# A change to a kernel

A Trainium2 kernel in raw Bass. Each change is traced through the code before it is run; then its result is given, and at the end why.

## The inputs

From the reference program:

~~~python
D_MODEL = 1024
BATCH = 1
SEQ = 256
DEPTH = 2
MEM_TOKENS = 256
GRID_W = 64
A_HEADS = 4
A_HEAD_DIM = D_MODEL // 8
A_WIDTH = A_HEADS * A_HEAD_DIM
A_CONV = 5
A_CHUNK = 128
B_HEADS = 8
B_HEAD_DIM = D_MODEL // 16
B_WIDTH = B_HEADS * B_HEAD_DIM
NA_ROWS = 8
NA_COLS = 16
C_HEADS = 8
C_HEAD_DIM = D_MODEL // 16
C_WIDTH = C_HEADS * 2 * C_HEAD_DIM
Q_BLOCK = 128
X_HEADS = 4
X_HEAD_DIM = D_MODEL // X_HEADS
FFN_HIDDEN = -(-8 * D_MODEL // (3 * 256)) * 256
ROPE_THETA = 10000.0
LN_EPS = 1e-5
DEEPNORM_ALPHA = (2 * DEPTH) ** 0.25
DEEPNORM_BETA = (8 * DEPTH) ** -0.25
N_EVEN = (DEPTH + 1) // 2
N_ODD = DEPTH // 2
EVEN_IN = 4 * A_WIDTH + 4 * A_HEADS + 3 * B_WIDTH
STATE_NEG = -1e30
MEM_LEN = 256
BLOCK_Q = 128
H_A = 8
DH_A = 64
DC_A = 128
H_IDX = 8
DH_IDX = 64
TOPK_MAX = 256
H_SB = 8
DH_SB = 64
C_CONV = 512
CONV_W = 3
W_A = H_A * DH_A
W_SB = H_SB * DH_SB
W_BRANCH = 512
N_BRANCH = 3
H_X = 4
DH_X = 128
D_FF = 2816
N_BUCKETS = 32
MAX_DISTANCE = 128
N_LN = 4
def setup_inputs(seed=0):
    out = dict(first_inputs(seed))
    for name, value in second_inputs(seed + 1).items():
        if name != "x":
            out[name + "_2"] = value
    return out
def setup_inputs(seed=0):
    import zlib
    import numpy as np
    out = dict(_drawn_inputs(seed))
    spreads = {}
    factors = {'even_rpb': 8.0,
     'odd_lambda': 6.864,
     'odd_subln_g': 7.336,
     'b_gate_2': 8.0,
     'kv_norm_g_2': 8.0,
     'rel_bias_2': 8.0}
    for name, (base, spread) in spreads.items():
        noise = np.random.default_rng([zlib.crc32(name.encode()), seed]).standard_normal(out[name].shape)
        drawn = base * np.exp(spread * noise) if base else spread * noise
        out[name] = __import__('jax').numpy.asarray(drawn.astype(out[name].dtype))
    for name, factor in factors.items():
        out[name] = (out[name] * factor).astype(out[name].dtype)
    return out
~~~

## The kernel

This version passes the check below. Parts that the changes do not touch are left out, as marked.

~~~python
from contextlib import ExitStack
import numpy as np
import concourse.bass as bass
from concourse import mybir
F32 = mybir.dt.float32
F32R = mybir.dt.float32r
ALU = mybir.AluOpType
ACT = mybir.ActivationFunctionType
AX = mybir.AxisListType.X
P = 128
D = 1024
KC = D // P
S = 256
TB = S // P
TILE = 2048
# ... lines 16 to 21 stand in the diff
LAM_INIT = 0.8 - 0.6 * float(np.exp(-0.3))
TOPK = 64
FOUND = -3e38
BUCKETS = 32
ROWS = {"even_conv_w": 0, "b_gate_2": 40, "conv_w_2": 88, "kv_norm_g_2": 112, "odd_subln_g": 114}
N_ROWS = 115
CONST = {}
# ... lines 29 to 40 left out
    qc, kc = (i % 64)[:, None], (np.arange(S) % 64)[None, :]
# ... lines 42 to 70 left out
def program(nc, ctx, A, out, LAST=14):
    def sb(name, shape, dt=F32, on=None):
        return (on or ctx).enter_context(nc.sbuf_tensor(name, shape, dt))
    def sem(name):
# ... lines 75 to 88 stand in the diff
    wh = sb("wh", [P, PARTS, TILE], F32R)
    wl = sb("wl", [P, PARTS, TILE], F32R)
    gb = sb("gb", [P, 2, D])
    ident = sb("ident", [P, P])
    ones = sb("ones", [P, P])
    st = ExitStack()
# ... lines 95 to 104 left out
    nmax = sb("nmax", [P, 2, 4])
# ... lines 106 to 123 stand in the diff
    qkT = sb("qkT", [P, KC, S], F32, st)
# ... lines 125 to 139 left out
    boneh = sb("boneh", [P, 512], F32, st)
    brel0 = sb("brel0", [BUCKETS, 8], F32, st)
    rpad = sb("rpad", [64, 2, 7, P], F32, st)
    st.close()
    st = ExitStack()
# ... lines 145 to 147 left out
    st = ExitStack()
# ... lines 149 to 152 left out
    dv = sb("dv", [P, TB, D], F32, st)
# ... lines 154 to 159 left out
    st = ExitStack()
# ... lines 161 to 164 left out
    ikT = sb("ikT", [P, S], F32, st)
    ckn = sb("ckn", [P, TB, P], F32, st)
    ckT = sb("ckT", [P, S], F32, st)
    iw = sb("iw", [P, TB, 8], F32, st)
# ... lines 169 to 171 left out
    vs = sb("vs", [P, TB, 512], F32, st)
# ... lines 173 to 185 left out
    qsT = z[:, 0, :].rearrange("p (c s) -> p c s", c=4)
# ... lines 187 to 192 stand in the diff
    bank_free = [sem(f"bank_free{b}") for b in range(8)]
# ... lines 194 to 196 left out
    def sig(name):
        if name not in named:
# ... lines 199 to 207 stand in the diff
    turn = {"acc": 0, "work": 0}
    halves = {}
    def result(name):
        b, n, _, _ = where[name]
        return ps[b], b, n
    SUB = []
    for layer in range(2):
        for kind in (("even", "odd")[layer], "cross", "ffn"):
            SUB.append((kind, 1, layer, 0))
    for layer in range(2):
        for kind, which in (("ffn", 0), ("merge", 0), ("cross", 0), ("ffn", 1)):
# ... lines 219 to 225 left out
    def ffn_weights(block_no, layer, which):
        if block_no == 1:
            return A["ffn_w_gu"][layer], A["ffn_w_down"][layer]
        return A["ffn_w_in_2"][layer, which], A["ffn_w_out_2"][layer, which]
    def norm_of(j):
        kind, blk, layer, which = SUB[j]
# ... lines 232 to 239 left out
    def cross_after(j):
        return j + 1 < LAST and SUB[j + 1][0] == "cross"
    def part_of(n, low):
# ... lines 243 to 251 stand in the diff
        b, _, _, freed = where[half_names[n - 1]] if in_banks[n - 1] else (None,) * 4
        if in_banks[n - 1]:
            eng.wait_ge(bank_free[b], freed)
# ... lines 255 to 258 left out
    def _(pe):
        owed = [0]
        counted = [0]
        def mm(o, a, b, start, stop, full=None, transpose=False):
# ... lines 263 to 269 stand in the diff
                counted[0] += owed[0]
                owed[0] = 0
        def take(name, ring="work", frees=1):
            b = turn[ring] % 4 + (4 if ring == "work" else 0)
            turn[ring] += 1
            if given[b]:
                pe.wait_ge(bank_free[b], given[b])
            given[b] += frees
            uses[b] += 1
            assert name not in where, name
            where[name] = [b, uses[b], 0, given[b]]
            return ps[b]
# ... lines 282 to 299 stand in the diff
            mm(o, ah, bh, False, last, full)
        def parts(name, in_bank=True):
            halves[name] = len(halves)
            half_names.append(name)
            copies.append((copies[-1] if copies else 0) + (not in_bank))
            in_banks.append(in_bank)
        def await_parts(n=None):
            await_halves(pe, len(halves) if n is None else n)
        def proj_T(name, pieces, nk, sh, sl, k0=0, ring="work", frees=1):
            h, l = weights(pieces, nk)
            o = take(name, ring, frees)
            for m in range(2):
                for k in range(nk):
                    c = slice(m * P, m * P + P)
                    three(o[:, m * S:m * S + S], h[:, k, c], l[:, k, c], sh[:, k0 + k, :], sl[:, k0 + k, :],
                          k == 0, k == nk - 1, name if m == 1 and k == nk - 1 else None)
            owed[0] += 1
        def proj_N(names, W, c0, width, k_total, sh, sl, steps=None, ring="work"):
# ... lines 318 to 332 left out
        def to_T(name, src, ring="work"):
# ... lines 334 to 337 left out
        def x_to_T(i, blocks=range(TB)):
# ... lines 339 to 353 left out
        def y_tile(j, W, half, k0, kc):
# ... lines 355 to 368 stand in the diff
        def y_step(j, W, half, k0, kc, sh, sl):
# ... lines 370 to 373 left out
        def out_proj(j, W, kc, sh, sl, need=None, steps=None):
# ... lines 375 to 402 stand in the diff
            tok = slice(t * P, t * P + P)
            width = h.shape[-1]
# ... lines 405 to 446 stand in the diff
            proj_T(("bgate", l_, n, i), [A["w_mix_in_2"][l_][:, c0:c0 + S]], KC, xh, xl)
        def conv_tile(l_, i):
            what, c0 = (("cc", 3272), ("ch", 3784), ("cb", 2760))[i % 3]
# ... lines 450 to 456 left out
        def cross_kv(j):
            _, blk, layer, _ = SUB[j]
            _, _, wkv, _, c = cross_of(blk, layer)
            await_parts()
            for n in range(2 * c):
                proj_T(("xk", j, n), [wkv[:, n * S:n * S + S]], KC, mh, ml)
            for half in range(c):
                for k0 in (0, 4):
                    if k0 and half == c - 1:
# ... lines 466 to 471 stand in the diff
            o = take(name)
# ... lines 473 to 476 left out
        def cross(j):
            _, blk, layer, _ = SUB[j]
            _, wq, _, wo, c = cross_of(blk, layer)
            await_parts()
# ... lines 481 to 486 left out
            for t in range(4 + 3):
# ... lines 488 to 499 left out
                if c == 2 and t == 5:
                    await_parts(base + 2)
# ... lines 502 to 513 left out
            out_proj(j, wo, 4 * c, oh, ol, steps=steps[c - 1:], need=lambda k: await_parts(base + k // c))
        def ffn(j):
# ... lines 516 to 534 stand in the diff
            h, l = weights([W[:, 2048:2064]], KC)
            o = take("gates")
            for t in range(TB):
                for k in range(KC):
                    tok = slice(t * P, t * P + P)
# ... lines 540 to 542 left out
            for n in range(4):
                proj_T(("aqk", n), [W[:, n * S:n * S + S]], KC, xh, xl)
                if n == 0:
                    pe.wait_ge(sig("rows_loaded"), 16 * 5)
                    o = take("cols")
# ... lines 548 to 557 stand in the diff
                proj_T(("bq", n), [W[:, 2064 + n * S:2064 + n * S + S]], KC, xh, xl)
# ... lines 559 to 655 left out
        def heads_out(name, u, v_of, p_of, ring="acc"):
# ... lines 657 to 662 left out
        def odd(j):
# ... lines 664 to 690 left out
            for t in range(8 + 3):
# ... lines 692 to 709 left out
                if t >= 3:
                    u = t - 3
                    await_read(("T", unit[0] + u), ("dv", 0, u // 4), ("dv", 1, u // 4))
# ... lines 713 to 720 left out
            await_parts()
# ... lines 722 to 725 left out
            await_parts()
            out_proj(j, wo, KC, oh, ol, steps=[(0, 4), (1, 4)])
# ... lines 728 to 747 stand in the diff
                mm(o[:, t * P:t * P + P], ckn[:, t, :], ident[:, :], True, True, ("ckT", l_) if t == 1 else None,
                   transpose=True)
            await_read(("ik", l_), ("iq", l_, 0), ("iq", l_, 1))
# ... lines 751 to 762 left out
            await_read(*[(what, l_, n) for what in ("qs", "ks") for n in range(2)])
            pe.wait_ge(sig("merge_loaded"), 32 * (l_ + 1))
            for pair in range(4 + 1):
# ... lines 766 to 771 left out
                if pair:
                    await_read(("vs", l_, 0), ("vs", l_, 1))
# ... lines 774 to 826 left out
            for n in range(4):
                for pos, i in enumerate(BRANCHES):
                    if 3 * n + pos >= 8:
                        gate_tile(l_, 3 * n + pos)
                    if n == 0:
                        await_parts(base if i == 0 else stick_parts)
# ... lines 833 to 835 left out
            await_parts(base + 2)
            y_step(j, wo, 0, 0, KC, oh, ol)
            y_step(j, wo, 1, 0, KC, oh, ol)
            await_parts()
# ... lines 840 to 846 left out
        for j, (kind, _, _, _) in enumerate(SUB[:LAST]):
            program_of[kind](j)
    raw_done = []
    for n, (pieces, _, _, _, _) in enumerate(weight_tiles):
        raw_done.append(16 * len(pieces) + (raw_done[n - RAW] if n >= RAW else 0))
    def raw_tile(n):
        _, nk, w, _, _ = weight_tiles[n]
        return raw[:, n % RAW, 0:nk * w]
    @block.scalar
    def _(act):
# ... lines 857 to 860 left out
        def split_to(n):
            while tile[0] <= min(n, len(weight_tiles) - 1):
# ... lines 863 to 874 stand in the diff
            act.wait_ge(bank_full[b], n)
            return ps[b]
        def await_read(name):
            act.wait_ge(bank_free[where[name][0]], where[name][3])
        def free(name, ins):
            ins.then_inc(bank_free[where[name][0]], 1)
# ... lines 881 to 884 left out
        def high(name, dst, src):
            assert halves[name] == high_no[0], name
            high_no[0] += 1
            act.activation(dst, src, ACT.Copy).then_inc(sig("part_high"), 1)
        def wait(name, n):
            act.wait_ge(sig(name), n)
        def quad(ap):
            return ap.rearrange("p (c s) -> p c s", c=4)
        def two(ap):
            return ap.rearrange("p (c s) -> p c s", c=2)
# ... lines 895 to 907 stand in the diff
                    x_to_T(j + 1, [t])
        def out_proj(j):
            if cross_after(j):
                for t in range(TB):
                    for half in range(2):
                        name = ("memT", j + 1, t, half)
                        high(name, mh[:, half * 4:half * 4 + 4, t * P:t * P + P], quad(get(name)[:, :]))
            norm(j)
            if cross_after(j):
                c = cross_of(SUB[j + 1][1], 0)[4]
                for n in range(2 * c):
                    name = ("xk", j + 1, n)
                    o = get(name)
                    free(name, act.activation(xk[:, 2 * n:2 * n + 2, :], two(o[:, :]), ACT.Copy))
                x_to_T(j + 1)
        def exps(g, src, dst, k0=0):
# ... lines 924 to 932 left out
        def softmax(n_units, biased, after, beside=None):
            for t in range(n_units + 3):
# ... lines 935 to 938 left out
# ... lines 939 to 945 stand in the diff
# ... lines 946 to 975 left out
        def ffn(j):
# ... lines 977 to 995 stand in the diff
# ... lines 996 to 998 left out
                free(("aqk", n),
                       act.activation(cpad[:, 2 * n:2 * n + 2, 2:2 + S], two(o[:, :]), ACT.Copy))
# ... lines 1001 to 1009 stand in the diff
# ... lines 1010 to 1019 left out
            act.activation(qkT[:, :, :], qkT[:, :, :], ACT.Silu).then_inc(sig("silu_done"), 1)
# ... lines 1021 to 1038 left out
            for t in range(TB):
                for d in range(2):
                    name = ("ST", d, t)
                    o = get(name)
                    free(name, act.activation(smT[:, d, t, :, :], quad(o[:, :]), ACT.Copy))
# ... lines 1044 to 1050 stand in the diff
                if u % 2:
# ... lines 1052 to 1091 left out
                        free(("S", g, c), exps(g, src, (prob, logit)[t % 2][:, c, :], k0=2 * c))
# ... lines 1093 to 1137 left out
        def merge(j):
            l_ = SUB[j][2]
# ... lines 1140 to 1151 stand in the diff
                    wait("scored", 8 * l_ + u - 1)
# ... lines 1153 to 1219 left out
        for j, (kind, _, _, _) in enumerate(SUB[:LAST]):
            program_of[kind](j)
    @block.vector
    def _(dve):
# ... lines 1224 to 1228 left out
        def split_to(n):
            while tile[0] <= min(n, len(weight_tiles) - 1):
                t = tile[0]
# ... lines 1232 to 1244 stand in the diff
            dve.wait_ge(bank_full[b], n)
            return ps[b]
        def free(name, ins):
            ins.then_inc(bank_free[where[name][0]], 1)
        def await_read(name):
            dve.wait_ge(bank_free[where[name][0]], where[name][3])
        def wait(name, n):
            dve.wait_ge(sig(name), n)
# ... lines 1253 to 1256 left out
        def low(name, dst, src, hi, from_bank=True):
            assert halves[name] == low_no[0], name
            low_no[0] += 1
            wait("part_high", low_no[0])
            assert in_banks[low_no[0] - 1] == from_bank, name
            ins = dve.tensor_tensor(dst, src, hi.bitcast(F32), ALU.subtract)
            if from_bank:
                free(name, ins)
            else:
                ins.then_inc(sig("part_low"), 1)
# ... lines 1267 to 1270 left out
        def two(ap):
            return ap.rearrange("p (c s) -> p c s", c=2)
        def along(v, n):
            return v.unsqueeze(2).broadcast_to([P, v.shape[1], n])
        def x_to_T(i, blocks=range(TB)):
# ... lines 1276 to 1282 stand in the diff
            _, _, c = norm_of(j)
# ... lines 1284 to 1292 stand in the diff
            by_block = not cross_after(j) and SUB[j][0] != "ffn"
# ... lines 1294 to 1351 left out
                free(("S", g), dve.tensor_tensor(logit[:, g % 2, :], o[:, :], bias_of(g), ALU.add))
# ... lines 1353 to 1366 left out
        def cross(j):
            c = cross_of(SUB[j][1], 0)[4]
            base = unit[0]
            def after(u):
                name = ("O", base + u)
# ... lines 1372 to 1399 stand in the diff
# ... lines 1400 to 1663 left out
        def merge(j):
            l_ = SUB[j][2]
# ... lines 1666 to 1672 stand in the diff
                o = get(name)
# ... lines 1674 to 1678 left out
            link(dve.reciprocal(cks[:, 0:2], cks[:, 2:4]))
# ... lines 1680 to 1697 stand in the diff
                    ins = dve.scalar_tensor_tensor(score[:, tb, :], prob[:, u % 2, tb * S:tb * S + S],
# ... lines 1699 to 1701 left out
            def choose(tb):
# ... lines 1703 to 1707 left out
# ... lines 1708 to 1714 stand in the diff
# ... lines 1715 to 1787 left out
        for j, (kind, _, _, _) in enumerate(SUB[:LAST]):
            program_of[kind](j)
    @block.gpsimd
    def _(pool):
# ... lines 1792 to 1795 left out
        def await_read(name):
            pool.wait_ge(bank_free[where[name][0]], where[name][3])
# ... lines 1798 to 1804 left out
        def gains(j):
# ... lines 1806 to 1808 left out
            for i, v in enumerate((g, b)):
                pool.dma_start(gb[:, i, :], v.partition_broadcast(P)).then_inc(sig("gains_loaded"), 16)
# ... lines 1811 to 1820 left out
        def even(j):
# ... lines 1822 to 1838 left out
            for pair in range(4):
# ... lines 1840 to 1844 left out
                pool.dma_start(rpb_d[:, pair * 14 * P:(pair + 1) * 14 * P],
# ... lines 1846 to 1854 stand in the diff
# ... lines 1855 to 1859 left out
            for u in range(2, 8):
# ... lines 1861 to 1863 left out
# ... lines 1864 to 1869 stand in the diff
            b, n, _, _ = where[("dv", 1, 0)]
# ... lines 1871 to 1875 left out
# ... lines 1876 to 1882 stand in the diff
            pool.dma_start(uk[:, :, :], A["w_uk_2"][l_].rearrange("(a b) d c -> (b d) a c", b=2))\
                .then_inc(sig("latent_weights"), 16)
            pool.dma_start(uv[:, :, :], A["w_uv_2"][l_].rearrange("h c d -> c h d")).then_inc(sig("latent_weights"), 16)
            pool.memset(zc[:, :, 0:2], 0.0).then_inc(sig("zc_pads"), 1)
            pool.wait_ge(sig("distances_stored"), 16)
# ... lines 1888 to 1924 left out
        for j, (kind, _, _, _) in enumerate(SUB[:LAST]):
# ... lines 1926 to 1930 left out
        c0 = CONST["ident"][0]
        sp.dma_start(ident[:, :], A["consts"][:, c0:c0 + P]).then_inc(sig("ident_loaded"), 16)
        sp.dma_start(x[:, :, :], A["x"][0].rearrange("(t p) d -> p t d", p=P)).then_inc(sig("x_loaded"), 16)
        for t, (pieces, nk, w, _, _) in enumerate(weight_tiles):
# ... lines 1935 to 1961 left out
~~~

## The check

Each version is built for the chip and then run in the instruction-level simulator with its race detector on. The run must end, and the outputs must be finite and agree with the reference within bounds. A version can fail by a data race, a semaphore race, a deadlock, NaN or inf, wrong values, a read of memory that it has not written, or a refusal by the build. The simulator fills memory that was never written with NaN and refuses most reads of bytes that still belong to an earlier tile.

## Change 1, to the kernel above

~~~diff
--- before.py
+++ after.py
@@ -16,6 +16,7 @@
 RAW, PARTS = 3, 3
 FFN = 2816
 HC = FFN // P
+PAIRS = (HC - 4) // 2
 ALPHA = 4.0 ** 0.25
 EPS = 1e-5
 NEG = -1e30
@@ -75,14 +76,16 @@
         return ctx.enter_context(nc.semaphore(name))
     x = sb("x", [P, TB, D])
     z = sb("z", [P, TB, D])
+    sb("gap_xh", [P, 112])
     xh = sb("xh", [P, KC, S], F32R)
     xl = sb("xl", [P, KC, S], F32R)
     st = ExitStack()
-    btab = sb("btab", [P, 8, 512], F32, st)
+    btab = sb("btab", [8, 512], F32, st)
     st.close()
     st = ExitStack()
     gs = sb("gs", [P, 8, 512], F32, st)
     st.close()
+    sb("gap_oh", [P, 16])
     oh = sb("oh", [P, KC, S], F32R)
     ol = sb("ol", [P, KC, S], F32R)
     raw = sb("raw", [P, RAW, TILE])
@@ -106,18 +109,28 @@
     psum_e = sb("psum_e", [P, 2, 4])
     rden = sb("rden", [P, 2, 4])
     st = ExitStack()
+    sb("gap_hh", [P, 48], F32, st)
     hh = sb("hh", [P, HC, S], F32R, st)
     hl = sb("hl", [P, HC, S], F32R, st)
     gate_s = sb("gate_s", [P, 2, 512], F32, st)
     hid = sb("hid", [P, 2, 512], F32, st)
     st.close()
     st = ExitStack()
+    sb("gap_mh", [P, 32], F32, st)
     mh = sb("mh", [P, KC, S], F32R, st)
     ml = sb("ml", [P, KC, S], F32R, st)
     mem_n = sb("mem_n", [P, TB, D], F32, st)
     xq = sb("xq", [P, KC, S], F32, st)
     xk = sb("xk", [P, KC, S], F32, st)
     xv = sb("xv", [P, TB, D], F32, st)
+    st.close()
+    st = ExitStack()
+    sb("gap_em", [P, 32], F32, st)
+    em_h = sb("em_h", [P, TILE], F32R, st)
+    em_l = sb("em_l", [P, TILE], F32R, st)
+    en_h = sb("en_h", [P, TILE], F32R, st)
+    sb("gap_en", [P, 3 * 2048 + 1040], F32, st)
+    en_l = sb("en_l", [P, TILE], F32R, st)
     st.close()
     st = ExitStack()
     ec = sb("ec", [P, 768], F32, st)
@@ -187,6 +200,7 @@
     ksT = z[:, 1, :].rearrange("p (c s) -> p c s", c=4)
     smT = z[:, :, :].rearrange("p a (b h l) -> p a b h l", b=2, h=4)
     rpb_d = nc.dram_tensor("rpb_rows", [64, 8 * 7 * P], F32, kind="Internal").ap()
+    row_d = nc.dram_tensor("bias_row", [8, 512], F32, kind="Internal").ap()
     bias_d = nc.dram_tensor("bias_rows", [P, 8 * 512], F32, kind="Internal").ap()
     ps = [ctx.enter_context(nc.psum_tensor(f"bank{b}", [P, 512], F32)) for b in range(8)]
     bank_full = [sem(f"bank_full{b}") for b in range(8)]
@@ -199,9 +213,9 @@
             named[name] = sem(name)
         return named[name]
     weight_tiles = []
-    held_by = {}
-    ring_tiles = [0]
-    entry_first, entry_tiles = {}, {}
+    ring = []
+    free_after = {}
+    entry_last = {}
     where = {}
     uses = [0] * 8
     given = [0] * 8
@@ -243,9 +257,17 @@
         _, nk, w, slot, _ = weight_tiles[n]
         if slot == "front":
             return (front_h, front_l)[low][:, 0:nk * w]
+        if slot == "side":
+            return (oh, ol)[low][:, :, :].rearrange("p k s -> p (k s)")[:, 0:nk * w]
         if slot == "back":
             return (hh, hl)[low][:, 0:KC, :].rearrange("p k s -> p (k s)")[:, 0:nk * w]
+        if slot == "mem":
+            return (em_h, em_l)[low][:, 0:nk * w]
+        if slot == "note":
+            return (en_h, en_l)[low][:, 0:nk * w]
         return (wh, wl)[low][:, slot, 0:nk * w]
+    def ring_tile(r):
+        return ring[min(r, len(ring) - 1)]
     half_names, copies, in_banks, mem_start = [], [], [], {}
     def await_halves(eng, n):
         eng.wait_ge(sig("part_high"), n)
@@ -263,7 +285,7 @@
             ins = pe.transpose(o, a, b) if transpose else pe.matmul(o, a, b, start=start, stop=stop)
             if full is not None:
                 bank = where[full][0]
-                where[full][2] = min(len(weight_tiles) - 1, counted[0])
+                where[full][2] = min(len(ring) - 1, counted[0])
                 ins.then_inc(bank_full[bank], 1)
             elif owed[0]:
                 ins.then_inc(sig("weights_used"), owed[0])
@@ -282,18 +304,25 @@
         def await_read(*names):
             for name in names:
                 pe.wait_ge(bank_free[where[name][0]], where[name][3])
-        def weights(pieces, nk, slot=None):
+        def order(pieces, nk, slot=None):
             n = len(weight_tiles)
             w = sum(piece.shape[-1] for piece in pieces)
             if slot is None:
-                slot = ring_tiles[0] % PARTS
-                ring_tiles[0] += 1
-            weight_tiles.append((pieces, nk, w, slot, held_by.get(slot)))
-            held_by[slot] = n
+                before = len(ring) - PARTS + 1
+                slot = len(ring) % PARTS
+                ring.append(n)
+            else:
+                before = free_after.get(slot, 0)
+            weight_tiles.append((pieces, nk, w, slot, before))
+            return n
+        def arrived(n):
+            _, nk, _, _, _ = weight_tiles[n]
             pe.wait_ge(sig("w_high"), n + 1)
             pe.wait_ge(sig("w_low"), n + 1)
             return (part_of(n, 0).rearrange("p (k c) -> p k c", k=nk),
                     part_of(n, 1).rearrange("p (k c) -> p k c", k=nk))
+        def weights(pieces, nk):
+            return arrived(order(pieces, nk))
         def three(o, ah, al, bh, bl, first, last, full=None):
             mm(o, ah, bl, first, False)
             mm(o, al, bh, False, False)
@@ -355,14 +384,12 @@
             if k0 == 0:
                 for t in range(TB):
                     take(("y", j, t, half), "acc")
-            if SUB[j][0] == "ffn" and half == 1 and k0 == 4:
-                held_by["back"] = len(weight_tiles)
             return weights([W[k0 * P:min(k0 + 4, kc) * P, half * 512:half * 512 + 512]], min(4, kc - k0))
-        def y_products(j, t, half, k0, kc, sh, sl, tile):
+        def y_products(j, t, half, k0, kc, sh, sl, tile, ks=None):
             h, l = tile
             name = ("y", j, t, half)
             o = ps[where[name][0]]
-            for k in range(k0, min(k0 + 4, kc)):
+            for k in ks or range(k0, min(k0 + 4, kc)):
                 tok = slice(t * P, t * P + P)
                 three(o[:, :], sh[:, k, tok], sl[:, k, tok], h[:, k - k0, :], l[:, k - k0, :], k == 0, k == kc - 1,
                       name if k == kc - 1 else None)
@@ -375,28 +402,59 @@
             if steps is None:
                 steps = [(half, k0) for half in range(2) for k0 in range(0, kc, 4)]
             held = 0 if cross_after(j) else min(PARTS, len(steps))
+            enters = j + 1 < LAST and not cross_after(j)
+            early, late = entry_slots(j) if enters else ([], [])
+            tiles = []
             for half, k0 in steps[:len(steps) - held]:
                 if need:
                     need(min(k0 + 4, kc))
                 y_step(j, W, half, k0, kc, sh, sl)
+                if (half, k0) in ((0, 4), (0, 12)) and enters:
+                    tiles.append(order_entry(j + 1, len(tiles), early.pop(0)))
                 if half == 0 and k0 + 4 >= kc and cross_after(j):
                     mem_start[j + 1] = len(halves)
                     mem_to_T(j + 1)
-            tiles = []
+            if enters and kc == HC:
+                free_after["back"] = len(ring) - 1
+            for slot in early:
+                tiles.append(order_entry(j + 1, len(tiles), slot))
+            held_tiles = []
             for half, k0 in steps[len(steps) - held:]:
                 if need:
                     need(min(k0 + 4, kc))
-                tiles.append(y_tile(j, W, half, k0, kc))
-                y_products(j, 0, half, k0, kc, sh, sl, tiles[-1])
+                held_tiles.append(y_tile(j, W, half, k0, kc))
+                if (half, k0) == steps[-1]:
+                    for slot in late:
+                        tiles.append(order_entry(j + 1, len(tiles), slot))
+                    if enters:
+                        entry_last[j + 1] = tiles[-1]
+                y_products(j, 0, half, k0, kc, sh, sl, held_tiles[-1])
             for i, (half, k0) in enumerate(steps[len(steps) - held:]):
-                if i == held - 1 and j + 1 < LAST:
+                ks = list(range(k0, min(k0 + 4, kc)))
+                if i == held - 1 and enters:
+                    y_products(j, 1, half, k0, kc, sh, sl, held_tiles[i], ks[:-1])
                     x_to_T(j + 1, [0])
-                y_products(j, 1, half, k0, kc, sh, sl, tiles[i])
+                    ks = ks[-1:]
+                y_products(j, 1, half, k0, kc, sh, sl, held_tiles[i], ks)
                 owed[0] += 1
             if cross_after(j):
                 cross_kv(j + 1)
-            elif j + 1 < LAST:
-                enter(j + 1)
+            elif enters:
+                enter(j + 1, tiles)
+        def entry_slots(j):
+            n = {"ffn": 3, "odd": 2, "merge": 3}[SUB[j + 1][0]]
+            return (["front", "side", "back"][:n], []) if SUB[j][0] == "ffn" else (["mem", "note"], ["front"])
+        def order_entry(i, n, slot):
+            kind, blk, layer, which = SUB[i]
+            if kind == "ffn":
+                w, _ = ffn_weights(blk, layer, which)
+                pieces = ([w[:, 0:S]], [w[:, FFN:FFN + S]], [w[:, S:S + P], w[:, FFN + S:FFN + S + P]])[n]
+                return order(pieces, KC, slot)
+            w = A["odd_w_in"][0] if kind == "odd" else A["w_mix_in_2"][layer]
+            c0 = 2048 if kind == "odd" else 2248
+            if n < 2:
+                return order([w[512 * n:512 * n + 512, c0:c0 + 512]], 4, slot)
+            return order([w[:, 512:640], w[:, 1152:1224]], KC, slot)
         def block_products(name, c0, tile, t, k0, n, first, last, full):
             h, l = tile
             o = ps[where[name][0]]
@@ -405,42 +463,32 @@
             for k in range(n):
                 three(o[:, c0:c0 + width], xh[:, k0 + k, tok], xl[:, k0 + k, tok], h[:, k, :], l[:, k, :],
                       first and k == 0, last and k == n - 1, name if full and k == n - 1 else None)
-        def enter(i):
-            kind, blk, layer, which = SUB[i]
-            entry_first[i] = len(weight_tiles)
-            if kind == "ffn":
-                wgu, _ = ffn_weights(blk, layer, which)
-                need = [(wgu[:, 0:S], KC, "front"), (wgu[:, FFN:FFN + S], KC, "back")]
-            elif kind == "odd":
-                w = A["odd_w_in"][0]
-                need = [(w[0:512, 2048:2560], 4, "front"), (w[512:1024, 2048:2560], 4, "back")]
-            else:
-                w = A["w_mix_in_2"][layer]
-                need = [(w[0:512, 2248:2760], 4, "front"), (w[512:1024, 2248:2760], 4, "back"),
-                        (w[:, 512:640], KC, None)]
-            tiles = []
+        def enter(i, tiles):
+            kind, _, layer, _ = SUB[i]
+            views = []
             for t in range(TB):
                 if t == 1:
                     x_to_T(i, [1])
                 await_parts()
-                if kind == "ffn":
-                    name = ("gu", i, t)
-                    take(name, "acc", frees=2)
-                else:
-                    name = ("dv", t, 0) if kind == "odd" else ("vs", layer, t)
-                    take(name, "acc")
-                for m, (piece, nk, slot) in enumerate(need):
+                for m, n in enumerate(tiles):
                     if t == 0:
-                        tiles.append(weights([piece], nk, slot))
+                        views.append(arrived(n))
+                    tile = views[m]
                     if kind == "ffn":
-                        block_products(name, m * S, tiles[m], t, 0, nk, True, True, m == 1)
+                        name = ("gu", i, t) if m < 2 else ("gv", i, t)
+                        if m != 1:
+                            take(name, "acc", frees=2)
+                        block_products(name, m % 2 * S, tile, t, 0, KC, True, True, m > 0)
                     elif m < 2:
-                        block_products(name, 0, tiles[m], t, 4 * m, nk, m == 0, m == 1, m == 1)
+                        name = ("dv", t, 0) if kind == "odd" else ("vs", layer, t)
+                        if m == 0:
+                            take(name, "acc")
+                        block_products(name, 0, tile, t, 4 * m, 4, m == 0, m == 1, m == 1)
                     else:
                         take(("ckv", layer, t))
-                        block_products(("ckv", layer, t), 0, tiles[m], t, 0, nk, True, True, True)
-            entry_tiles[i] = len(need)
-            owed[0] += len(need)
+                        block_products(("ckv", layer, t), 0, tile, t, 0, KC, True, True, True)
+            for slot in ("front", "side"):
+                free_after[slot] = len(ring) + 1
         def gate_tile(l_, k):
             n, i = k // 3, BRANCHES[k % 3]
             c0 = 4296 + 1024 * i + n * S
@@ -466,6 +514,8 @@
                         x_to_T(j)
                     proj_N([("xv", j, t, half) for t in range(TB)], wkv, 512 * c + half * 512, 512, KC, mh, ml, [k0],
                            "acc" if half == c - 1 else "work")
+            for slot in ("mem", "note"):
+                free_after[slot] = len(ring) + 1
         def transposed_probs(u, src):
             pe.wait_ge(sig("prob_ready"), unit[0] + u + 1)
             name = ("T", unit[0] + u)
@@ -516,19 +566,23 @@
             _, blk, layer, which = SUB[j]
             wgu, wdown = ffn_weights(blk, layer, which)
             base = len(halves)
-            for q in range(1, HC // 2):
-                proj_T(("gate", j, q), [wgu[:, q * S:q * S + S]], KC, xh, xl)
-                if q == 1:
-                    await_read(("gu", j, 0), ("gu", j, 1))
-                    o = take(("hid", j, 0))
-                    for t in range(TB):
-                        for m in range(2):
-                            mm(o[:, m * S + t * P:m * S + t * P + P], hid[:, t, m * P:m * P + P], ident[:, :],
-                               True, True, ("hid", j, 0) if t == 1 and m == 1 else None, transpose=True)
-                    parts(("hid", j, 0))
-                proj_T(("up", j, q), [wgu[:, FFN + q * S:FFN + q * S + S]], KC, xh, xl)
+            c0 = S + P
+            for q in range(PAIRS):
+                proj_T(("gate", j, q), [wgu[:, c0 + q * S:c0 + q * S + S]], KC, xh, xl)
+                if q == 0:
+                    await_read(("gu", j, 0), ("gu", j, 1), ("gv", j, 0), ("gv", j, 1))
+                    for i, ms in enumerate(((0, 1), (2,))):
+                        o = take(("hid_T", j, i))
+                        for m in ms:
+                            for t in range(TB):
+                                mm(o[:, m % 2 * S + t * P:m % 2 * S + t * P + P], hid[:, t, m * P:m * P + P], ident[:, :],
+                                   True, True, ("hid_T", j, i) if t == 1 and m == ms[-1] else None, transpose=True)
+                        parts(("hid_T", j, i))
+                proj_T(("up", j, q), [wgu[:, FFN + c0 + q * S:FFN + c0 + q * S + S]], KC, xh, xl)
                 parts(("hid", j, q), in_bank=False)
-            out_proj(j, wdown, HC, hh, hl, need=lambda k: await_parts(base + (k + 1) // 2))
+            proj_T(("last", j), [wgu[:, FFN - P:FFN], wgu[:, 2 * FFN - P:2 * FFN]], KC, xh, xl, frees=2)
+            parts(("hid", j, PAIRS), in_bank=False)
+            out_proj(j, wdown, HC, hh, hl, need=lambda k: await_parts(base + (1 + k // 2 if k < HC else 3 + PAIRS)))
         def even(j):
             W = A["even_w_in"][0]
             await_parts()
@@ -548,10 +602,8 @@
                     mm(o[:, 0:N_ROWS], prow[0:N_ROWS, :], ident[0:N_ROWS, 0:N_ROWS], True, True, "cols", transpose=True)
             proj_N([("av", t) for t in range(TB)], W, 1024, 512, KC, xh, xl)
             pe.wait_ge(sig("rel_loaded"), 32)
-            for hd in range(8):
-                o = take(("tab", hd), "acc")
-                mm(o[:, :], brel0[:, hd:hd + 1].broadcast_to([BUCKETS, P]), boneh[0:BUCKETS, :], True, True,
-                   ("tab", hd))
+            o = take("tab", "acc")
+            mm(o[0:8, :], brel0[:, :], boneh[0:BUCKETS, :], True, True, "tab")
             for n in range(2):
                 proj_T(("ao", n), [W[:, 1536 + n * S:1536 + n * S + S]], KC, xh, xl)
             def bq_tile(n):
@@ -728,20 +780,14 @@
         def merge(j):
             _, _, l_, _ = SUB[j]
             W = A["w_mix_in_2"][l_]
-            h, l = weights([W[:, 1152:1216], W[:, 1152:1216], W[:, 1216:1224]], KC)
-            o = take(("ik", l_))
-            for k in range(KC):
-                three(o[:, 0:S], h[:, k, 0:P], l[:, k, 0:P], xh[:, k, :], xl[:, k, :], k == 0, k == KC - 1,
-                      ("ik", l_) if k == KC - 1 else None)
-            o = take(("iw", l_))
-            for t in range(TB):
-                for k in range(KC):
-                    tok = slice(t * P, t * P + P)
-                    three(o[:, t * 8:t * 8 + 8], xh[:, k, tok], xl[:, k, tok], h[:, k, P:P + 8], l[:, k, P:P + 8],
-                          k == 0, k == KC - 1, ("iw", l_) if t == 1 and k == KC - 1 else None)
-            owed[0] += 1
             for n in range(2):
                 proj_T(("iq", l_, n), [W[:, 640 + n * S:640 + n * S + S]], KC, xh, xl)
+                if n == 0:
+                    o = take(("ik", l_))
+                    for t in range(TB):
+                        pe.wait_ge(sig("index_keys"), 2 * l_ + t + 1)
+                        mm(o[:, t * P:t * P + P], z[:, 1, t * P:t * P + P], ident[:, :], True, True,
+                           ("ik", l_) if t == 1 else None, transpose=True)
             pe.wait_ge(sig("ckv_normed"), 2 * (l_ + 1))
             o = take(("ckT", l_))
             for t in range(TB):
@@ -863,12 +909,12 @@
                 t = tile[0]
                 act.wait_ge(raw_full[t % RAW], raw_done[t])
                 before = weight_tiles[t][4]
-                if before is not None:
-                    act.wait_ge(sig("weights_used"), before + 1)
+                if before > 0:
+                    act.wait_ge(sig("weights_used"), before)
                 act.activation(part_of(t, 0), raw_tile(t), ACT.Copy).then_inc(sig("w_high"), 1)
                 tile[0] += 1
         def ahead(name, look=PARTS - 1):
-            split_to(where[name][2] + look)
+            split_to(ring_tile(where[name][2] + look))
         def get(name, look=PARTS - 1):
             b, n, _, _ = where[name]
             ahead(name, look)
@@ -895,13 +941,13 @@
         def x_to_T(i, blocks=range(TB)):
             for t in blocks:
                 for half in range(2):
-                    o = get(("xT", i, t, half), 1 if i == 0 or len(blocks) < TB else PARTS - 1)
+                    o = get(("xT", i, t, half), 1 if i == 0 else 0 if len(blocks) < TB else PARTS - 1)
                     high(("xT", i, t, half), xh[:, half * 4:half * 4 + 4, t * P:t * P + P], quad(o[:, :]))
         def norm(j):
             for t in range(TB):
-                ahead(("y", j, 1 if cross_after(j) else t, 1))
-                if j + 1 in entry_first:
-                    split_to(entry_first[j + 1] + (1 if t == 0 else entry_tiles[j + 1] - 1))
+                ahead(("y", j, 1 if cross_after(j) else t, 1), PARTS - 1 if t == 0 or cross_after(j) else 0)
+                if j + 1 in entry_last:
+                    split_to(entry_last[j + 1])
                 wait("var_ready", 2 * j + t + 1)
                 act.activation(mv[:, t, 2:3], mv[:, t, 1:2], ACT.Sqrt).then_inc(sig("std_ready"), 1)
                 if j + 1 < LAST and not cross_after(j):
@@ -939,7 +985,7 @@
                 if t < n_units:
                     g = unit[0] + t
                     if biased:
-                        split_to(where[("S", g)][2] + PARTS - 1)
+                        split_to(ring_tile(where[("S", g)][2] + PARTS - 1))
                         src = logit[:, g % 2, :]
                     else:
                         src = get(("S", g))
@@ -977,19 +1023,30 @@
             for t in range(TB):
                 o = get(("gu", j, t))
                 free(("gu", j, t), act.activation(gate_s[:, t, 0:S], o[:, 0:S], ACT.Silu))
-            for q in range(1, HC // 2 + 1):
-                if q < HC // 2:
+                o = get(("gv", j, t))
+                free(("gv", j, t), act.activation(gate_s[:, t, S:S + P], o[:, 0:P], ACT.Silu))
+            for q in range(PAIRS + 2):
+                if q < PAIRS:
                     o = get(("gate", j, q))
-                    if q == 1:
-                        await_read(("gu", j, 1))
+                    if q == 0:
+                        await_read(("gv", j, 0))
+                        await_read(("gv", j, 1))
                     free(("gate", j, q), act.activation(gate_s[:, q % 2, :], o[:, :], ACT.Silu))
-                if q == 1:
-                    o = get(("hid", j, 0))
-                    high(("hid", j, 0), hh[:, 0:2, :], two(o[:, :]))
-                else:
+                elif q == PAIRS:
+                    o = get(("last", j))
+                    free(("last", j), act.activation(gate_s[:, q % 2, 0:S], o[:, 0:S], ACT.Silu))
+                if q == 0:
+                    for i, w in enumerate((2, 1)):
+                        o = get(("hid_T", j, i))
+                        high(("hid_T", j, i), hh[:, 2 * i:2 * i + w, :], o[:, 0:w * S].rearrange("p (c s) -> p c s", c=w))
+                elif q <= PAIRS:
                     ahead(("up", j, q - 1))
                     await_read(("up", j, q - 1))
-                    high(("hid", j, q - 1), hh[:, 2 * q - 2:2 * q, :], two(hid[:, (q - 1) % 2, :]))
+                    high(("hid", j, q - 1), hh[:, 2 * q + 1:2 * q + 3, :], two(hid[:, (q - 1) % 2, :]))
+                else:
+                    ahead(("last", j))
+                    await_read(("last", j))
+                    high(("hid", j, PAIRS), hh[:, HC - 1, :], hid[:, PAIRS % 2, 0:S])
             out_proj(j)
         def even(j):
             for n in range(4):
@@ -1001,9 +1058,8 @@
             wait("abs_f", 1)
             link(act.activation(lf[:, 1, :, :], lf[:, 0, :, :], ACT.Exp, scale=-1.0))
             act.activation(lf[:, 2, :, :], lf[:, 1, :, :], ACT.Ln, bias=1.0).then_inc(sig("softplus_f"), 1)
-            for hd in range(8):
-                o = get(("tab", hd))
-                free(("tab", hd), act.activation(btab[:, hd, :], o[:, :], ACT.Copy))
+            o = get("tab")
+            free("tab", act.activation(btab[:, :], o[0:8, :], ACT.Copy))
             for n in range(2):
                 o = get(("ao", n))
                 free(("ao", n), act.activation(ao[:, 2 * n:2 * n + 2, :], two(o[:, :]), ACT.Sigmoid))
@@ -1044,7 +1100,7 @@
             key(1)
             for t in range(TB):
                 await_read(("hT", t))
-                wait("distances_stored", 16)
+                wait("row_stored", 16)
                 high(("aT", t), oh[:, 0:4, t * P:t * P + P], quad(probT[:, t, :]))
             base = unit[0]
             def after(u):
@@ -1140,12 +1196,13 @@
             ahead(("ckv", l_, 1))
             wait("ckv_var", l_ + 1)
             act.activation(cks[:, 2:4], cks[:, 0:2], ACT.Sqrt).then_inc(sig("ckv_std"), 1)
-            o = get(("ik", l_))
-            free(("ik", l_), act.activation(ikT[:, :], o[:, 0:S], ACT.Copy))
             for n in range(2):
                 o = get(("iq", l_, n))
                 free(("iq", l_, n),
                        act.activation(iqT[:, 2 * n:2 * n + 2, :], two(o[:, :]), ACT.Copy))
+                if n == 0:
+                    o = get(("ik", l_))
+                    free(("ik", l_), act.activation(ikT[:, :], o[:, 0:S], ACT.Copy))
             for u in range(8):
                 o = get(("dot", l_, u))
                 if u >= 2:
@@ -1232,13 +1289,13 @@
                 dve.wait_ge(raw_full[t % RAW], raw_done[t])
                 dve.wait_ge(sig("w_high"), t + 1)
                 before = weight_tiles[t][4]
-                if before is not None:
-                    dve.wait_ge(sig("weights_used"), before + 1)
+                if before > 0:
+                    dve.wait_ge(sig("weights_used"), before)
                 dve.tensor_tensor(part_of(t, 1), raw_tile(t), part_of(t, 0).bitcast(F32), ALU.subtract)\
                    .then_inc(sig("w_low"), 1)
                 tile[0] += 1
         def ahead(name, look=PARTS - 1):
-            split_to(where[name][2] + look)
+            split_to(ring_tile(where[name][2] + look))
         def get(name, look=PARTS - 1):
             b, n, _, _ = where[name]
             ahead(name, look)
@@ -1276,7 +1333,7 @@
             for t in blocks:
                 for half in range(2):
                     name = ("xT", i, t, half)
-                    o = get(name, 1 if i == 0 or len(blocks) < TB else PARTS - 1)
+                    o = get(name, 1 if i == 0 else 0 if len(blocks) < TB else PARTS - 1)
                     c = slice(half * 4, half * 4 + 4)
                     low(name, xl[:, c, t * P:t * P + P], quad(o[:, :]), xh[:, c, t * P:t * P + P])
         def out_proj(j):
@@ -1284,9 +1341,9 @@
             def residual(t, half):
                 f = slice(half * 512, half * 512 + 512)
                 name = ("y", j, t, half)
-                if half and j + 1 in entry_first:
-                    split_to(entry_first[j + 1] + (1 if t == 0 else entry_tiles[j + 1] - 1))
-                o = get(name, 1 if t and half and not cross_after(j) else PARTS - 1)
+                if half and j + 1 in entry_last:
+                    split_to(entry_last[j + 1])
+                o = get(name, 0 if t and (half or by_block) and not cross_after(j) else PARTS - 1)
                 free(name, dve.scalar_tensor_tensor(z[:, t, f], x[:, t, f], ALPHA / c, o[:, :], ALU.mult, ALU.add))
                 await_read(name)
                 link(dve.bn_stats(stat[:, t, half, :], z[:, t, f]))
@@ -1372,28 +1429,38 @@
                 o = get(name)
                 k = slice(c * u, c * u + c)
                 low(name, ol[:, k, :], o[:, 0:c * S].rearrange("p (c s) -> p c s", c=c), oh[:, k, :])
-            split_to(where[("S", base)][2] + PARTS - 1)
+            split_to(ring_tile(where[("S", base)][2] + PARTS - 1))
             softmax(4, False, after)
             out_proj(j)
         def ffn(j):
             for t in range(TB):
-                name = ("gu", j, t)
-                o = get(name)
-                dve.wait_ge(bank_free[where[name][0]], where[name][3] - 1)
-                free(name, dve.tensor_tensor(hid[:, t, 0:S], gate_s[:, t, 0:S], o[:, S:2 * S], ALU.mult))
-            o = get(("hid", j, 0))
-            low(("hid", j, 0), hl[:, 0:2, :], two(o[:, :]), hh[:, 0:2, :])
-            for q in range(1, HC // 2 + 1):
-                if q < HC // 2:
-                    name = ("up", j, q)
+                for name, c0, w in ((("gu", j, t), 0, S), (("gv", j, t), S, P)):
                     o = get(name)
-                    await_read(("gate", j, q))
+                    dve.wait_ge(bank_free[where[name][0]], where[name][3] - 1)
+                    free(name, dve.tensor_tensor(hid[:, t, c0:c0 + w], gate_s[:, t, c0:c0 + w], o[:, w:2 * w], ALU.mult))
+            for i, w in enumerate((2, 1)):
+                o = get(("hid_T", j, i))
+                k = slice(2 * i, 2 * i + w)
+                low(("hid_T", j, i), hl[:, k, :], o[:, 0:w * S].rearrange("p (c s) -> p c s", c=w), hh[:, k, :])
+            for q in range(PAIRS + 2):
+                if q <= PAIRS:
+                    name = ("up", j, q) if q < PAIRS else ("last", j)
+                    o = get(name)
+                    if q < PAIRS:
+                        await_read(("gate", j, q))
+                    else:
+                        dve.wait_ge(bank_free[where[name][0]], where[name][3] - 1)
                     if q >= 2:
                         copy_used(("hid", j, q - 2))
-                    free(name, dve.tensor_tensor(hid[:, q % 2, :], gate_s[:, q % 2, :], o[:, :], ALU.mult))
-                if q >= 2:
-                    k = slice(2 * q - 2, 2 * q)
+                    if q < PAIRS:
+                        free(name, dve.tensor_tensor(hid[:, q % 2, :], gate_s[:, q % 2, :], o[:, :], ALU.mult))
+                    else:
+                        free(name, dve.tensor_tensor(hid[:, q % 2, 0:S], gate_s[:, q % 2, 0:S], o[:, S:2 * S], ALU.mult))
+                if 1 <= q <= PAIRS:
+                    k = slice(2 * q + 1, 2 * q + 3)
                     low(("hid", j, q - 1), hl[:, k, :], two(hid[:, (q - 1) % 2, :]), hh[:, k, :], False)
+                elif q > PAIRS:
+                    low(("hid", j, PAIRS), hl[:, HC - 1, :], hid[:, PAIRS % 2, 0:S], hh[:, HC - 1, :], False)
             out_proj(j)
         def even(j):
             o = get("gates")
@@ -1666,7 +1733,10 @@
             for t in range(TB):
                 name = ("ckv", l_, t)
                 o = get(name)
-                free(name, dve.tensor_copy(ckn[:, t, :], o[:, 0:P]))
+                dve.tensor_copy(ckn[:, t, :], o[:, 0:P])
+                dve.tensor_copy(z[:, 1, t * P:t * P + P].rearrange("p (a c) -> p a c", a=2),
+                                o[:, P:P + 64].unsqueeze(1).broadcast_to([P, 2, 64])).then_inc(sig("index_keys"), 1)
+                free(name, dve.tensor_scalar(iw[:, t, :], o[:, 192:200], float(8 ** -0.5 * 64 ** -0.5), None, ALU.mult))
                 await_read(name)
             for t in range(TB):
                 name = ("vs", l_, t)
@@ -1680,18 +1750,13 @@
             for t in range(TB):
                 dve.tensor_scalar(ckn[:, t, :], ckn[:, t, :], cks[:, t:t + 1], None, ALU.mult)\
                    .then_inc(sig("ckv_normed"), 1)
-            name = ("iw", l_)
-            o = get(name)
-            free(name, dve.tensor_scalar(iw[:, :, :], o[:, 0:16].rearrange("p (t h) -> p t h", t=TB),
-                                         float(8 ** -0.5 * 64 ** -0.5), None, ALU.mult))
-            await_read(name)
             g = pc[:, ROWS["kv_norm_g_2"] + l_:ROWS["kv_norm_g_2"] + l_ + 1]
             name = ("ckT", l_)
             o = get(name)
             free(name, dve.tensor_scalar(ckT[:, :], o[:, 0:S], g, None, ALU.mult))
             wait("merge_loaded", 32 * (l_ + 1))
             for u in range(8):
-                split_to(where[("dot", l_, u)][2] + PARTS - 1)
+                split_to(ring_tile(where[("dot", l_, u)][2] + PARTS - 1))
                 await_read(("dot", l_, u))
                 for tb in range(TB):
                     before = sc_[:, tb * S:tb * S + S] if u == 0 else score[:, tb, :]
@@ -1708,7 +1773,7 @@
                 dve.tensor_tensor(selm[:, tb, :], selm[:, tb, :], sc_[:, tb * S:tb * S + S], ALU.add)\
                    .then_inc(sig("chosen"), 1)
             choose(0)
-            split_to(where[("qa", l_, 1)][2] + PARTS - 1)
+            split_to(ring_tile(where[("qa", l_, 1)][2] + PARTS - 1))
             choose(1)
             for pair in range(4 + 1):
                 units = (2 * pair, 2 * pair + 1) if pair < 4 else ()
@@ -1846,9 +1911,8 @@
                                rpad[:, :, :, :].rearrange("p h r c -> p (h r c)"))\
                     .then_inc(sig("rpb_stored"), 16)
                 pool.wait_ge(sig("rpb_stored"), 16 * (pair + 1))
-            await_read(("tab", 7))
-            pool.dma_start(bias_d, btab[:, :, :].rearrange("p h c -> p (h c)"))\
-                .then_inc(sig("distances_stored"), 16)
+            await_read("tab")
+            pool.dma_start(row_d, btab[:, :]).then_inc(sig("row_stored"), 16)
             load(0)
             load(1)
             mask(0)
@@ -1864,6 +1928,9 @@
                 if u >= 3:
                     mask(u - 1)
             mask(7)
+            pool.wait_ge(sig("row_stored"), 16)
+            pool.dma_start(bias_d, row_d.rearrange("h c -> (h c)").partition_broadcast(P))\
+                .then_inc(sig("distances_stored"), 16)
             unit[0] += 8
             biased[0] += 8
         def odd(j):
@@ -1876,7 +1943,7 @@
             unit[0] += 8
         def merge(j):
             l_ = SUB[j][2]
-            b, n, _, _ = where[("vs", l_, 1)]
+            b, n, _, _ = where[("ckv", l_, 1)]
             pool.wait_ge(bank_full[b], n)
             const(sc_[:, :], "topk_causal", 1536, "merge_loaded")
             const(tge[:, :], "tri_ge", P, "merge_loaded")
~~~

### Trace

1. The hunks in order.
- `PAIRS = 9`. Gaps are added before `xh`, `oh`, `hh` and `mh`, and `btab` shrinks to `[8, 512]`.
- New overlays `em_h`, `em_l`, `en_h`, `en_l`. New DRAM tensor `row_d`.
- `held_by` gives way to `ring`, `free_after` and `entry_last`, with slots "side", "mem" and "note".
- `weights` splits into `order` and `arrived`. `out_proj` orders the entry tiles early and `enter` consumes them.
- The FFN entry takes three column chunks, then nine pairs and `last`.
- The even bias table becomes one matmul, a row store and a broadcast DMA.
- Merge folds `ik` and `iw` into the `ckv` bank, through `z[:, 1]` and `index_keys`. Pool's merge gate moves to `("ckv", l_, 1)`.

2. Overlay bytes, from the region base.
- FFN: `hh` 192..22720, `hl` 22720..45248, `gate_s` to 49344, `hid` to 53440.
- Cross: `mh` 128..8320, `ml` to 16512, `mem_n` to 24704, `xq` to 32896, `xk` to 41088, `xv` to 49280.
- Entry: `em_h` and `em_l` equal `mh` and `ml`, `en_h` equals `mem_n`, the gap of 28736 bytes ends at 53440, and `en_l` is 53440..61632.

Do the entry tiles hit live `xq`, `xk`, `xv`, `gate_s` or `hid`? No range meets them. `hh` and `hl` do cover `em` and `en_h`, but ACT writes them only after `get(("hid_T", j, i))`. Those transposes follow every entry product on PE, and the Trainium skill's TensorE page says matmuls complete in program order.

3. Reuse counts. Ring tile r gets `before = r - 2`, so `weights_used >= r - 2` says tile r-3 is used, and slot r % 3 is free. Entry tiles no longer add to `owed`, so the count is over ring tiles alone. `free_after["back"] = len(ring) - 1` is set after nine FFN steps, the last being half 1, k0 = 8. The wait is met when k0 = 4 of half 1 is done, which is the last read of chunks 0..7. That is exact.

4. Do "front" and "side" come free too early? `free_after = len(ring) + 1` after `enter` asks that the next ring tile be used, which follows all entry products. "side" is ordered only from an FFN, after the cross product has read `oh`. "mem" and "note" ask for the first query tile R' after `cross_kv`.

5. Could that deadlock? With c = 1 the ring is R', R'+1, then wo0 = R'+2, with mem and note before wo0. `("xq", j, 0)` records R' and looks 2 ahead, so ACT waits for `weights_used >= R'+1`. That increment sits on the first score product, ahead of the products of tile R'+1, which each splitter has already split before reaching mem. PE proceeds and the wait ends. The S names clamp at `len(ring) - 1`, at most R'+1, so look 2 stops at wo1 at the latest and does not touch front during softmax.

6. Acc banks in `enter` for an FFN: the takes before it are y(0,0), y(1,0), y(0,1), y(1,1). Then `gu0` waits on y(0,0), `gv0` on y(1,0), `gu1` on y(0,1) and `gv1` on y(1,1). All four y banks are full before `enter`, and DVE reaches its residuals without a product of `enter` at t = 0. `split_to(entry_last)` on DVE and ACT needs only held ring tiles and counts already reachable. No cycle appears.

7. FFN chunks: the entry gives 0..2, pair q gives 2q+3 and 2q+4, q = 8 gives 19 and 20, `last` gives 21. `need`: k = 4 gives 3 parts (T0, T1, hid 0), k = 8 gives 5, k = 20 gives 11, k = 22 gives 12. There are 2 + 9 + 1 = 12 parts. ACT, DVE and PE use the same order.

8. Does `gate_s` or `hid` get overwritten early? At q = 0 ACT awaits both `gv` banks, and DVE reads gu0, gv0, gu1, gv1 in order. At q = 9 it writes slot 1, and up 7 was awaited at q = 8. DVE writes `hid[:, 0]` at q = 0 after `get(("hid_T", j, 1))`, so the transposes are over. At q >= 2 `copy_used` covers q-2. `last` has `frees=2`, and DVE waits for `where[3] - 1`, so ACT and DVE do not read that bank together.

9. Bias table: `brel0` `[32, 8]` by `boneh` `[32, 512]` fills `o[0:8, :]`. ACT copies 8 partitions, Pool awaits "tab", stores the row, waits 16, then broadcasts 4096 values to `bias_d`. ACT waits `row_stored` before writing `oh`, which overlays `btab`. Merge still waits `distances_stored`. The bytes read are written and ordered.

10. Merge keys: the third tile is 128 + 72 = 200 columns, with keys at 128..191 and weights at 192..199. DVE writes the keys twice into 128 columns of `z[:, 1]`, matching the old doubled stationary operand, and PE waits `2*l_ + t + 1`. Is block 1 of `z` still needed when the t = 0 keys are written? DVE's own low copies of `xT` block 1 come first in its out_proj, and they need the transposes of the normalised block 1. ACT rewrites `ksT` later, and the ks projection appears to follow the `ik` transposes, though its line is left out.

11. The back tile in merge occupies 192..6592 and 22720..29120 until `ckv` t = 1. `iw` is now written at t = 0. It sits about 1 KiB past `ckn`, which was already written while a back tile was live. The exact start is in left-out lines, and nothing printed puts it inside either range. Pool's loads now wait for `ckv` 1, which matches the longer life.

12. `gap_oh` shifts `oh` and `ol` by 64 bytes against `gs`. An `ol` pair now covers all but 64 bytes of its old gs slot and the first 64 bytes of the next. Whether gates in `gs` are still unread when merge writes its parts depends on left-out lines. No printed line shows a conflict. The full space total cannot be formed either.

13. Forecast: the printed counts, parts, banks and overlays close. The riskiest new access is the write of keys into `z[:, 1]`, closed by DVE's earlier `low` of `xT` block 1 and by `index_keys`. What remains is the unseen `gs` shift, which is possible and not shown. A pass is expected.

Verdict before the run: it passes the check (chance of passing: 75 in 100).

### Result

The version failed with a data race.

~~~text
RaceCondition: Single-core race (core 0)
READ(gs) without proper synchronization with prior op WRITE(ol) which is DVE instruction #967, but this READ is only synchronized with DVE instructions through #966.
Prior Instruction I-22696 : DVE TensorTensor wait:S[part_high]>=109 out=[dt.float32r@ol_set:[[2048, 128], [1, 512]]] in=[dt.float32@logit_set:[[1024, 128], [1, 512]], dt.float32@oh_set:[[2048, 128], [1, 512]]] op=AluOpType.subtract  update:S[part_low]++1
Current Instruction I-22704 : DVE TensorTensor wait:S[merged_ready]>=1 out=[dt.float32@logit_set+512:[[1024, 128], [1, 512]]] in=[dt.float32@gs_set+2560:[[4096, 128], [1, 512]], dt.float32@bank5_set:[[512, 128], [1, 512]]] op=AluOpType.mult  update:S[bank_free5]++1
~~~

## Trying a fix

Step 12 has this fault: `gap_oh` moves `ol`, not `gs`. #967 writes `ol` bytes 8256..10304 from the shared base; I-22704 reads `gs_set+2560`, bytes 10240..12288. The shared 64 bytes, unread gates, are overwritten. `gs` must shift too, so the gap belongs before both overlays.

~~~diff
--- before.py
+++ after.py
@@ -80,4 +80,5 @@
     xh = sb("xh", [P, KC, S], F32R)
     xl = sb("xl", [P, KC, S], F32R)
+    sb("gap_oh", [P, 16])
     st = ExitStack()
     btab = sb("btab", [8, 512], F32, st)
@@ -86,5 +87,4 @@
     gs = sb("gs", [P, 8, 512], F32, st)
     st.close()
-    sb("gap_oh", [P, 16])
     oh = sb("oh", [P, KC, S], F32R)
     ol = sb("ol", [P, KC, S], F32R)
~~~

With the gap first, `gs`, `oh` and `btab` share a base again, so 512 elements of `ol` meet exactly one `gs` slot, as in the passing kernel. `oh` and everything after it keep their addresses, and the space total and all counts stay. The remaining risk is a second fault hidden behind this one, in the later merge or in overlays whose lines are left out. A pass is likely. Chance of passing: 83 in 100.

The patched version deadlocked.

~~~text
DeadlockException: Deadlock detected!
simulate(): machine quiescent with 6 timeline(s) still parked — deadlock:
  Core 0: ACT waits for PE, PE waits for ACT.
  Core 0: ACT is stuck at I-19160 (Activation, kernel.py:914): weights_used (Sem125) is 204 and must be >= 205. PE I-10403 (Matmult, kernel.py:285) would add 1, but comes 1 instruction after I-10402, where PE is stuck; 145 more instructions would add to it.
  Core 0: PE is stuck at I-10402 (EventSemaphore, just before kernel.py:285): bank_free4 (Sem112) is 85 and must be >= 86. ACT I-19168 (Activation, kernel.py:1009) would add 1, but comes 5 instructions after I-19160, where ACT is stuck; 49 more instructions would add to it.
[cut]
~~~

### A second try, on top of the first

The race is gone; the deadlock it hid shows. ACT line 914 splits a tile needing `weights_used` 205. Step 5's R' is likely 204: `cross_kv` gives "mem" and "note" `len(ring) + 1`, 205, and c = 1 orders both before wo0. `ahead` for `("xq", j, 0)` reaches wo0, so ACT splits "mem" first. PE's increment, I-10403, stands behind `bank_free4`, which ACT releases only five instructions later, at line 1009, likely a query copy. Step 5 missed that wait. The count must cover the last reads of `mh` and `ml`, by key and value tiles up to R'-1, all in the ring. `weights_used >= len(ring)` says that, and 204 is reached. "front" and "side" keep the 1, since entry tiles are uncounted.

~~~diff
--- before.py
+++ after.py
@@ -516,5 +516,5 @@
                            "acc" if half == c - 1 else "work")
             for slot in ("mem", "note"):
-                free_after[slot] = len(ring) + 1
+                free_after[slot] = len(ring)
         def transposed_probs(u, src):
             pe.wait_ge(sig("prob_ready"), unit[0] + u + 1)
~~~

At the reported stop `weights_used` is already 204, so ACT can split "mem", "note" and then wo0, whose own count is also R', and reach the release of bank 4. PE then counts the next tile. The increment for the last value tile comes after its products, so `mh` and `ml` are free. The other cross with c = 1 gets the same cure. A later fault, not yet reached, remains possible, though a pass is likely. Chance of passing: 80 in 100.

The patched version passed the check.

The passing run confirms both edits together, on the simulator and not on a chip; the first edit alone deadlocked, and the second was not run alone. The patch cures both faults and gives up nothing of the change: `gs` and `btab` move 64 bytes, and the count for "mem" and "note" drops by one. R' as 204 and the query copy rest on left-out lines, as does `proj_N`'s increment after its products. The second try names `mh` and `ml` but omits `mem_n`, which lies under `en_h`. `mem_to_T(j + 1)` comes before `cross_kv(j + 1)` on PE, so the same count covers its transposes; that these are the last reads of `mem_n` rests on left-out lines.

## Why change 1 failed

Two overlays used slot by slot must keep the offset that the order of their reads and writes assumes. Before the change `ol` began at B+8192, with B the start of `gs`, so its first 512-float write filled slot 4 exactly and missed slot 5.

The message shows the read synchronised only up to the instruction before that write. The Trainium skill's VectorE page says its DRAIN does not make a same-engine read after write safe. A chip would be harmed: once the write lands, 16 gate values per partition are replaced by `ol` data, and a wait would only make that certain.

The second fault has its own rule: an engine must not wait for an increment that lies behind a wait for its own later work. Before the change no memory-side tile stood between the query tiles and wo0, so ACT had no such count to meet there.

The trace in hindsight. Step 12 had the race in hand: "An `ol` pair now covers all but 64 bytes of its old gs slot and the first 64 bytes of the next." It left open whether the next slot's gates were spent. Step 13 was wrong that the printed "overlays close" and that the write of keys into `z[:, 1]` was the riskiest access. Its "counts" did not close either, as the deadlock shows.

A count was available. `gs` has 8 slots, and `if 3 * n + pos >= 8:` shows eight gates made ahead, three per n. After n = 0, five are still live. A shifted first pair touches slots 0 and 1 through `oh` and 4 and 5 through `ol`: four slots, against three spent gates. Unless the part waited for later gates, a live one had to be hit, whatever the slot map.

Step 5 asked the right question about the deadlock and had the right tiles, but answered "PE proceeds and the wait ends". It checked that the next query tile was split, not that PE could reach its increment without a bank that ACT still had to free. It also did not ask whether the extra 1 was needed, although the last readers of `mh` and `ml` are ring tiles.

The overlay bytes in step 2 and the part counts in step 7 recount correctly. Step 2 names only ACT as the writer of `hh` and `hl`; DVE writes `hl`, after its own `get` of the same transposes, so the order it found still holds. The patched version leaves both as they were.

To carry over. When padding is inserted between a closed overlay and the buffers that reuse its bytes slot by slot, recompute every slot pair, and count live slots against the slots each shifted write touches. When a tile is ordered earlier, ask for a count that covers its slot's last reader and can be reached without later work of the waiting engine: trace every wait in front of that increment.
